# A change to a kernel

A Trainium2 kernel in raw Bass. Each change is traced through the code before it is run; then its result is given, and at the end why.

## The inputs

From the reference program:

~~~python
D_MODEL = 2048
BATCH = 1
SEQ = 512
DEPTH = 1
D_MIX = D_MODEL
WIDTH_A = D_MIX // 2
WIDTH_B = D_MIX - WIDTH_A
CHUNK = 128
HEADS_A = 8
DH_A = WIDTH_A // HEADS_A
HEADS_B = 16
DH_B = WIDTH_B // HEADS_B
Q_BLOCK = 128
EPS = 1e-6
SPLIT_SIZES = (WIDTH_A, WIDTH_A, WIDTH_A, WIDTH_B, WIDTH_B, WIDTH_B, WIDTH_B, HEADS_B)
D_IN = sum(SPLIT_SIZES)
DEPTH_2 = 2
GRID_W = 64
CTX_LEN = 256
GLA_HEADS = 4
GLA_DK = 256
GLA_DV = 256
GLA_KEY_W = GLA_HEADS * GLA_DK
GLA_VAL_W = GLA_HEADS * GLA_DV
GLA_GATE_RANK = 16
GLA_TAU = 16.0
GLA_CHUNK = 64
CONV_W = D_MODEL // 2
CONV_K = 3
POOL_W = D_MODEL
POOL_WINDOWS = (2, 4, 8, 16)
POOL_GROUP = POOL_W // len(POOL_WINDOWS)
E_SIZES = (GLA_KEY_W, GLA_VAL_W, GLA_GATE_RANK, GLA_GATE_RANK, GLA_KEY_W, GLA_VAL_W,
           CONV_W, CONV_W, CONV_W, CONV_W)
E_IN = sum(E_SIZES)
E_STATE_COLS = GLA_KEY_W + GLA_VAL_W + 2 * GLA_GATE_RANK
E_MIX = GLA_VAL_W + CONV_W
O_IN = 2 * POOL_W
LN_EPS = 1e-5
_drawn_inputs = setup_inputs
def setup_inputs(seed=0):
    out = dict(first_inputs(seed))
    for name, value in second_inputs(seed + 1).items():
        if name != "x":
            out[name + "_2"] = value
    return out
def setup_inputs(seed=0):
    import zlib
    import numpy as np
    out = dict(_drawn_inputs(seed))
    spreads = {}
    factors = {'b_ada': 4.917,
     'ln_v_b': 8.0,
     'ctx_2': 8.0,
     'c_ctx_2': 8.0,
     'b_ada_2': 6.424,
     'w_gate_f_2': 8.0,
     'b_gate_f_2': 8.0,
     'w_gate_b_2': 8.0,
     'b_gate_b_2': 8.0,
     'gla_norm_w_2': 47.913,
     'pool_scale_2': 46.305}
    for name, (base, spread) in spreads.items():
        noise = np.random.default_rng([zlib.crc32(name.encode()), seed]).standard_normal(out[name].shape)
        drawn = base * np.exp(spread * noise) if base else spread * noise
        out[name] = jnp.asarray(drawn.astype(out[name].dtype))
    for name, factor in factors.items():
        out[name] = (out[name] * factor).astype(out[name].dtype)
    return out
~~~

## The kernel

This version passes the check below. Parts that the changes do not touch are left out, as marked.

~~~python
import numpy as np
import concourse.bass as bass
from concourse import mybir
P = 128
D = 2048
S = 512
SC = 256
KT = D // P
GC = 512
NT = S // P
NTC = SC // P
EPS, LN_EPS = 1e-6, 1e-5
ALPHA = float(np.float32(4.0 ** 0.25))
TAU = 16.0
HEADS_A, HEADS_B, DH_B = 8, 16, 64
GLA_HEADS, DK = 4, 256
GRID_R, GRID_W = 8, 64
LEVELS = (64, 32, 16, 8, 4, 2, 1)
RING = 4
RAW = 4
NEG = -1.0e30
B1, E_IN = "w_in", "w_in_e_2"
def plan():
    g = []
    def add(name, w, col, n, mode, operand, kt=KT, tile0=0, tok=S, width=GC):
# ... lines 26 to 49 left out
    for i in range(4):
        g.append(dict(name="pool", i=i, n=4, w=f"w_pool_2.{i}", col=0, width=GC, mode="T", operand=6,
                      kt=4, tile0=4 * i, tok=S, part=None))
    add("wo3", "w_out_o_2", 0, 4, "T", 7)
    first = {}
# ... lines 55 to 65 stand in the diff
            part += 1
    return g, first, total
GROUPS, FIRST, CHUNKS = plan()
DVE_EVAC = ("wo1", "wo2", "wo3", "xp", "pool")
N_START = 8
VEC = {}
# ... lines 72 to 74 left out
    VEC[_n] = _at
# ... lines 76 to 88 left out
def attention_first(k):
    return FIRST[("ua", "ga")[k]]
def level_tiles(n):
    return T_HEAD + sum(T_LEVEL[:n + 1]) if n >= 0 else T_HEAD + n + 1
# ... lines 93 to 98 stand in the diff
AT_CTOK, AT_KC, AT_VC, AT_RC, AT_WGC = 8704, 8704, 10752, 12800, 13056
AT_LAC, AT_TC, AT_STO = 0, 4096, 13056
# ... lines 101 to 103 left out
AT_ROWS, AT_GATE = 2048, 4352
AT_OUT = 8704
ARENA = 17408
class Build:
    def __init__(self, nc, A, out):
        self.nc, self.A, self.out = nc, A, out
# ... lines 110 to 112 left out
        self.op_hi = sb("op_hi", [P, KT, S], f32r)
        self.op_lo = sb("op_lo", [P, KT, S], f32r)
        self.Y = sb("Y", [P, KT, S])
        self.w_raw = sb("w_raw", [P, RAW, 2, GC])
        self.w_hi = sb("w_hi", [P, RING, GC], f32r)
        self.w_lo = sb("w_lo", [P, RING, GC], f32r)
        self.a_raw = sb("a_raw", [P, 2, 2, GC])
        self.acc = sb("acc", [P, 2, 2, GC])
        self.const = sb("const", [P, N_CONST])
        self.masks = sb("masks", [P, 2 * len(LEVELS), P], u8)
        self.vec = sb("vec", [P, NVEC])
        self.mod = sb("mod", [P, 144 + 32])
        self.bf = sb("bf", [P, 1])
        self.small = sb("small", [P, 96])
        self.arena = sb("arena", [P, ARENA])
        self.ps = nc.alloc_psum_tensor("ps", [P, 8, GC], f32)
# ... lines 129 to 132 left out
        self.tri_le = c[:, 6 * P:7 * P]
        self.restart = c[:, 7 * P:7 * P + S]
        self.x_sp = nc.dram_tensor("x_spill", (P, KT, S), f32, kind="Internal").ap()
        self.f_sp = nc.dram_tensor("f_spill", (HEADS_B, S), f32, kind="Internal").ap()
        self.s_sp = nc.dram_tensor("state_spill", (P, GLA_HEADS, 4 * DK), f32, kind="Internal").ap()
        self.c_sp = nc.dram_tensor("conv_spill", (P, 2 * GLA_HEADS, 4 * S), f32, kind="Internal").ap()
        self.sems = {}
# ... lines 140 to 146 stand in the diff
            n *= k
        assert word + n <= ARENA, (word, shape)
        v = self.arena[:, word:word + n]
        if len(shape) == 2:
            v = v.rearrange("p (a b) -> p a b", a=shape[0])
        if len(shape) == 3:
            v = v.rearrange("p (a b c) -> p a b c", a=shape[0], b=shape[1])
        return v
    def sem(self, name):
        if name not in self.sems:
            self.sems[name] = self.nc.alloc_semaphore(name)
        return self.sems[name]
    def weight(self, g):
        name, _, part = g["w"].partition(".")
# ... lines 161 to 166 stand in the diff
    return 12 <= part < 20
TMP_USERS = ("ua", "ga", "gb", "egb")
def tmp_uses(n):
    return sum(x["name"] in TMP_USERS for x in GROUPS[:n])
def sync_program(B, sp):
    A, sem, at = B.A, B.sem, B.at
# ... lines 173 to 193 left out
    vector("ln_g", A["ln_g_2"].rearrange("l (k p) -> (l k) p", p=P))
    vector("ln_b", A["ln_b_2"].rearrange("l (k p) -> (l k) p", p=P))
    vector("gla_w", cut(A["gla_norm_w_2"][0]))
    vector("conv", A["conv_w_2"][0].rearrange("t (k p) -> (t k) p", p=P))
# ... lines 198 to 224 stand in the diff
        sp.dma_start(B.w_raw[:, slot, :, 0:g["width"]],
                     B.weight(g)[:, tiles, g["col"]:g["col"] + g["width"]]).then_inc(B.w_in[slot], 16)
    def modulation(n, m):
        part, o = GROUPS[n]["part"], ordinal(n)
        if part is None:
            return
# ... lines 231 to 236 stand in the diff
    def stream(n, middle=None):
        pairs = GROUPS[n]["kt"] // 2
        before = n and GROUPS[n - 1]["part"] is not None
        if GROUPS[n]["part"] is None and not before and not middle and pairs == 8 and GROUPS[n]["name"] != "egb":
# ... lines 241 to 261 left out
            sp.wait_ge(sem("spilled"), 16 * (1 + ("wo1", "wo2", "wo3").index(GROUPS[n]["name"])))
# ... lines 263 to 266 left out
    def attention_turn(r, k):
# ... lines 268 to 273 left out
        for m in range(KT // 2):
            slot = (g["kc"] // 2 + m) % RAW
# ... lines 276 to 296 left out
    def head_turn(i):
        g = GROUPS[FIRST["beside"]]
        for m in range(KT):
            slot = (g["kc"] // 2 + m) % RAW
            sp.wait_ge(sem("lo_done"), i * 32 + (g["kc"] + 2 * m - 2 * RAW + 2))
            col = g["col"] + m // 8 * GC
# ... lines 303 to 318 left out
    def conv_loads(i, m):
# ... lines 320 to 324 left out
        if 0 <= j < 8:
            if j >= CONV_SLOTS:
                sp.wait_ge(sem("conv_done"), j - CONV_SLOTS + 1)
            src = B.c_sp.rearrange("p (v h) (t s) -> p v (h t) s", v=4, t=4)
# ... lines 329 to 336 stand in the diff
    for n, name in enumerate(names):
        g = GROUPS[n]
        if name == "beside":
# ... lines 340 to 343 left out
            continue
        if name in ("ua", "ga"):
            if g["i"] == 0:
# ... lines 347 to 357 stand in the diff
            sp.wait_ge(sem("f_summed"), 1)
            sp.dma_start(B.f_sp, B.arena[96:112, AT_F:AT_F + S]).then_inc(sem("f_spilled"), 16)
            sp.wait_ge(sem("f_spilled"), 16)
            for b in range(NT):
# ... lines 362 to 365 left out
        if name == "wo1" and g["i"] == 3:
            sp.dma_start(at(AT_CTOK, NTC, D), A["ctx_2"][0].rearrange("(n p) d -> p n d", p=P)).then_inc(sem("ctx_in"), 16)
# ... lines 368 to 370 left out
    for t in range(NT):
        sp.wait_ge(sem("out_rows"), t + 1)
        sp.dma_start(B.out[0, t * P:(t + 1) * P, :], at(AT_OUT, 2, D)[:, t % 2, :]).then_inc(sem(f"out_done_{t % 2}"), 16)
    for k in range(2):
        sp.wait_ge(sem(f"out_done_{k}"), 16 * NT // 2)
def gate_weights(B, sp, dst, cols, signal):
    for d, (w, b) in enumerate((("w_gate_f_2", "b_gate_f_2"), ("w_gate_b_2", "b_gate_b_2"))):
        sp.dma_start(dst[16 * d:16 * d + 16, d, :], B.A[w][0][:, cols]).then_inc(signal, 16)
# ... lines 379 to 387 stand in the diff
    pool.wait_ge(B.bank_free[n % 2], n // 2 + 1)
    nc.gpsimd.memset(at(AT_WGC, 1, 2048)[0:33, 0, :], 0.0)
# ... lines 390 to 399 left out
def scalar_program(B, act):
    nc, sem, at, ps, Y = B.nc, B.sem, B.at, B.ps, B.Y
    ACT = mybir.ActivationFunctionType
    f32 = mybir.dt.float32
    Act = nc.scalar.activation
    def high_tile(c, width):
        raw, fill = c // 2 % RAW, c // (2 * RAW)
        if c % 2 == 0:
            act.wait_ge(B.w_in[raw], 16 * (fill + 1))
        if c >= RING:
            act.wait_ge(sem("w_used"), c - RING + 1)
        Act(B.w_hi[:, c % RING, 0:width], B.w_raw[:, raw, c % 2, 0:width], ACT.Copy).then_inc(sem("hi_done"), 1)
    def step(n, t):
        c, k, width = GROUPS[n]["kc"], GROUPS[n]["kt"], GROUPS[n]["width"]
        after = GROUPS[n + 1]["width"] if n + 1 < len(GROUPS) else 0
# ... lines 415 to 418 left out
    def ahead(n):
        c, k, width = GROUPS[n]["kc"], GROUPS[n]["kt"], GROUPS[n]["width"]
        after = GROUPS[n + 1]["width"] if n + 1 < len(GROUPS) else 0
# ... lines 422 to 435 left out
            high_tile(GROUPS[n]["kc"] + 4 + t, GC)
# ... lines 437 to 446 left out
            Act(B.op_hi[:, t, 0:tok], src(t), ACT.Copy).then_inc(sem("op_high"), 1)
            if 4 <= t < 4 + early(first_use(operand)):
                step(first_use(operand), t - 4)
    def from_mod(operand, tok=S, m=None):
        def src(t):
            if m is not None and t % 4 == 0 and t < 12:
                gains(m, t // 4 + 1)
            act.wait_ge(sem("modulated"), modulated(operand) + t + 1)
            return at(TMP, 4, S)[:, t % 4, 0:tok]
        split_hi(operand, src, tok)
    def from_y(operand, first=0, tiles=KT):
# ... lines 458 to 460 left out
    def norm(m, chunks=4):
        sqr = at(AT_SQ, 2, 2048)
        for j in range(4):
            if m >= 2:
                act.wait_ge(sem("centred"), 4 * (m - 2) + j + 1)
            elif m == 1:
                n = FIRST["wo1"] + j
                act.wait_ge(B.bank_free[n % 2], n // 2 + 1)
            if m == 0:
                act.wait_ge(sem("x_turned"), 4 * j + 4)
            k = 4 * m + j
            if j >= 2:
                act.wait_ge(sem("squares_summed"), k - 1)
# ... lines 474 to 491 stand in the diff
                last = Act(Y[:, t, :], Y[:, t, :], ACT.Copy, scale=scale)
            else:
                b = VEC["ln_b"] + 16 * (m - 2) + t
                last = Act(Y[:, t, :], Y[:, t, :], ACT.Identity, scale=scale, bias=B.vec[:, b:b + 1])
        last.then_inc(sem("scaled"), 1)
    act.wait_ge(sem("columns"), 1)
    Act(B.vec[:, :], ps[:, 0, 0:NVEC], ACT.Copy)
    nc.scalar.drain()
    Act(B.vec[:, 0:48], B.vec[:, 0:48], ACT.Silu).then_inc(sem("vec_ready"), 1)
# ... lines 501 to 508 stand in the diff
            if i == 0:
                gla_scalar(B, act)
            continue
        if name in ("ua", "ga"):
# ... lines 513 to 518 stand in the diff
            ahead(n)
        bank = 4 * (n % 2)
        free = B.bank_free[n % 2]
# ... lines 522 to 529 stand in the diff
            act.wait_ge(sem("bf_in"), 16)
            Act(f, ps[96:112, bank, :], ACT.Identity, bias=B.bf[96:112, :]).then_inc(free, 1)
# ... lines 532 to 535 left out
            nc.scalar.drain()
            Act(f2, f2, ACT.Ln, bias=1.0).then_inc(sem("f_log"), 1)
# ... lines 538 to 543 stand in the diff
        if name == "v":
            Act(at(AT_V, NT, 1024)[:, :, i * GC:(i + 1) * GC], banks, ACT.Copy).then_inc(free, 1)
            if i == 1:
                nc.scalar.drain()
                act.wait_ge(sem("value_normed"), 2)
                act.wait_ge(sem("mixing"), HEADS_A)
        if name in TMP_USERS:
            act.wait_ge(sem("tmp_free"), tmp_uses(n) + 1)
            Act(at(TMP, 4, S), banks, ACT.Silu).then_inc(sem("tmp_full"), 1)
            nc.scalar.drain().then_inc(free, 1)
# ... lines 554 to 558 left out
        if name == "cr":
            Act(B.arena[0:32, AT_RC:AT_RC + SC], ps[0:32, bank, 0:SC], ACT.Copy).then_inc(free, 1)
            norm(1)
        if name == "ck":
            Act(at(AT_KC, NTC, 1024)[:, :, i * GC:(i + 1) * GC], ps[:, bank:bank + 2, :], ACT.Copy).then_inc(free, 1)
# ... lines 564 to 602 left out
def modulated(operand):
    return MOD_OPERANDS[operand]
def attention_scalar(B, act, k):
    nc, sem, at, ps, Y = B.nc, B.sem, B.at, B.ps, B.Y
    ACT = mybir.ActivationFunctionType
    Act = nc.scalar.activation
    logit, p_t = at(AT_LOGIT, 2, S), at(AT_PT, 2, S)
    kc = GROUPS[attention_first(k)]["kc"]
# ... lines 611 to 657 left out
    nc, sem, at, ps = B.nc, B.sem, B.at, B.ps
    ACT = mybir.ActivationFunctionType
    Act = nc.scalar.activation
# ... lines 661 to 664 left out
    Act(tc, tc, ACT.Exp, scale=-1.0)
    nc.scalar.drain()
    Act(tc, tc, ACT.Ln, bias=1.0).then_inc(sem("ctx_log"), 1)
# ... lines 668 to 673 left out
    nc, sem, at, ps, Y = B.nc, B.sem, B.at, B.ps, B.Y
    ACT = mybir.ActivationFunctionType
    Act = nc.scalar.activation
# ... lines 677 to 679 left out
    first = FIRST["beside"]
    kc = GROUPS[first]["kc"]
# ... lines 682 to 684 left out
    act.wait_ge(sem("part_tile"), KT * ordinal(first))
# ... lines 686 to 711 left out
        Act(tmp, tmp, ACT.Exp, scale=-1.0)
        high_to(6)
        nc.scalar.drain()
        Act(tmp, tmp, ACT.Ln, bias=1.0).then_inc(sem("g_log"), 1)
# ... lines 716 to 750 left out
        Act(at(AT_R, 1, S), at(AT_R, 1, S), ACT.Exp, scale=-0.5).then_inc(sem("o_deviation"), 1)
# ... lines 752 to 754 left out
def tensor_program(B, pe):
    nc, sem, at, ps, Y = B.nc, B.sem, B.at, B.ps, B.Y
    f32 = mybir.dt.float32
    mm = nc.tensor.matmul
    def turn(out, src, rows=P):
        return nc.tensor.transpose(out, src, B.ident[0:rows, 0:rows])
    def reduce_parts(parity, out):
        for v in range(2):
            for j in range(4):
                last = mm(out[:, 4 * v + j:4 * v + j + 1], B.acc[:, parity, v, j * P:(j + 1) * P], B.ones[:, 0:1],
                          start=True, stop=True)
        return last
    def tile_products(g, n, slot, t, taken=None, left=None):
        bank = 4 * (n % 2)
        k = g["tile0"] + t
        first, last_t = t == 0, t == g["kt"] - 1
        hi, lo = B.w_hi[:, slot, :], B.w_lo[:, slot, :]
        if g["mode"] == "T":
            w, tok = g["width"], g["tok"]
            for j in range((w + P - 1) // P):
# ... lines 775 to 778 left out
                    pe.wait_ge(sem("part_taken"), taken)
                dst = ps[0:m, bank + j, 0:tok]
# ... lines 781 to 784 left out
        else:
            for j in range(g["tok"] // P):
                if j == 3 and taken is not None:
                    pe.wait_ge(sem("part_taken"), taken)
                dst = ps[:, bank + j, :]
# ... lines 790 to 805 left out
            tile_products(g, n, (g["kc"] + t) % RING, t, taken if t == 0 else None).then_inc(sem("w_used"), 1)
            if hook and t == 5:
                o = ordinal(n)
                pe.wait_ge(sem("part_tile"), c(KT * o, 2 * KT))
                pe.wait_ge(B.bank_free[(n - 1) % 2], c((n - 1) // 2 + 1, 1))
                reduce_parts((o - 1) % 2, ps[:, 4 * ((n + 1) % 2) + 3, :]).then_inc(sem("part_summed"), 1)
# ... lines 812 to 820 left out
    def norm_squares(m):
        sqr = at(AT_SQ, 2, 4, S)
        for j in range(4):
# ... lines 824 to 826 left out
            last.then_inc(sem("squares_summed"), 1)
# ... lines 828 to 832 left out
        last = turn(ps[:, 0, r * P:r * P + k], rows[0:k, r, :], k)
    last.then_inc(sem("columns"), 1)
    pe.wait_ge(sem("x_in"), 16)
    x_tok = at(AT_X_TOK, NT, D)
    for t in range(KT):
        if t >= 4:
            pe.wait_ge(sem("x_turned"), t - 3)
# ... lines 840 to 843 left out
    for h in range(HEADS_A):
# ... lines 845 to 853 stand in the diff
        if pairs == 1:
            group(first)
            group(first + 1)
        else:
            with pe.Fori(0, pairs) as r:
# ... lines 859 to 869 stand in the diff
    run(F["wo1"], 1)
    run(F["wo1"] + 2, 1)
    pe.wait_ge(sem("ctx_in"), 16)
    c_tok = at(AT_CTOK, NTC, D)
    for n in range(F["cr"] - 2, F["cr"]):
        pe.wait_ge(B.bank_free[n % 2], n // 2 + 1)
    for t in range(KT):
        if t >= 4:
            pe.wait_ge(sem("modulated"), modulated(2) + t - 3)
# ... lines 879 to 881 left out
    pe.wait_ge(sem("modulated"), modulated(2) + KT)
# ... lines 883 to 903 left out
    run(F["wo3"], 2)
    norm_sums(3)
    norm_squares(3)
# ... lines 907 to 927 stand in the diff
        last.then_inc(sem("mixing"), 1)
    pe.wait_ge(sem("mixed"), HEADS_A)
    pe.sem_inc(sem("scores"), 1)
    pe.sem_inc(sem("pv"), 2)
    pe.sem_inc(sem("p_turned"), 2)
    pe.sem_inc(sem("o_turned"), 2)
def attention_tensor(B, pe, k, tile_products):
    nc, sem, at, ps = B.nc, B.sem, B.at, B.ps
    mm = nc.tensor.matmul
# ... lines 937 to 939 left out
    with pe.Fori(0, 2) as i:
        def tile(t):
            pe.wait_ge(sem("lo_done"), i * 16 + (g["kc"] + t + 1))
            def left(bank):
                pe.wait_ge(sem("gate_left"), i * 4 + (8 * k + bank + 1))
            tile_products(g, 0, (g["kc"] + t) % RING, t, left=left if t == 0 else None).then_inc(sem("w_used"), 1)
# ... lines 946 to 951 left out
        for s in range(18):
            if s < 16:
                pair, half, b = s // 8, s // 4 % 2, s % 4
# ... lines 955 to 983 left out
def context_tensor(B, pe):
    nc, sem, at, ps = B.nc, B.sem, B.at, B.ps
    mm = nc.tensor.matmul
    for n in (FIRST["cv"], FIRST["cv"] + 1):
# ... lines 988 to 994 stand in the diff
            for c in range(2):
                last = mm(ps[:, 4 * d + 2 * t + c, :], r_c[0:33, t * P:(t + 1) * P], wg[0:33, d, c * GC:(c + 1) * GC],
# ... lines 997 to 1019 left out
def gla_tensor(B, pe, tile_products):
    nc, sem, at, ps = B.nc, B.sem, B.at, B.ps
    mm = nc.tensor.matmul
# ... lines 1023 to 1028 left out
    pe.wait_ge(sem("part_taken"), ordinal(FIRST["ev"] + 1))
    kc = GROUPS[FIRST["beside"]]["kc"]
# ... lines 1031 to 1109 left out
def vector_program(B, dve):
    nc, sem, at, ps, Y = B.nc, B.sem, B.at, B.ps, B.Y
    ALU, AX = mybir.AluOpType, mybir.AxisListType
    f32 = mybir.dt.float32
    V = nc.vector
    def low_tile(c, width):
        dve.wait_ge(sem("hi_done"), c + 1)
        if c >= RING:
            dve.wait_ge(sem("w_used"), c - RING + 1)
        V.tensor_tensor(B.w_lo[:, c % RING, 0:width], B.w_raw[:, c // 2 % RAW, c % 2, 0:width],
                        B.w_hi[:, c % RING, 0:width].bitcast(f32), ALU.subtract).then_inc(sem("lo_done"), 1)
    def part_tile(n, t, r=0):
        part, o = GROUPS[n]["part"], ordinal(n)
# ... lines 1123 to 1125 left out
            dve.wait_ge(sem("part_tile"), r * 8 + KT * o + t)
        for v, first in enumerate(vectors):
            col = B.vec[:, first + t:first + t + 1] if isinstance(r, int) else B.vec[:, bass.ds(r * 8 + (first + t), 1)]
            sums = B.acc[:, o % 2, v, :]
            last = V.scalar_tensor_tensor(out=sums, in0=B.a_raw[:, t // 2 % 2, t % 2, :], scalar=col, in1=sums,
                                          op0=ALU.mult, op1=ALU.add)
        last.then_inc(sem("part_tile"), 1)
# ... lines 1133 to 1138 left out
        after = GROUPS[n + 1]["width"] if n + 1 < len(GROUPS) else 0
        if t < g["kt"] - 4:
            low_tile(g["kc"] + 4 + t, g["width"])
        elif after:
            low_tile(g["kc"] + 4 + t, after)
# ... lines 1144 to 1149 left out
    def ahead(n):
        g = GROUPS[n]
        c, k, width, part = g["kc"], g["kt"], g["width"], g["part"]
        after = GROUPS[n + 1]["width"] if n + 1 < len(GROUPS) else 0
# ... lines 1154 to 1181 left out
        V.scalar_tensor_tensor(out=v[:, :, 1:], in0=u[:, :, :-1], scalar=tap[0], in1=v[:, :, 1:],
                               op0=ALU.mult, op1=ALU.add)
        V.drain()
        V.scalar_tensor_tensor(out=v[:, :, :-1], in0=u[:, :, 1:], scalar=tap[2], in1=v[:, :, :-1],
                               op0=ALU.mult, op1=ALU.add)
        V.drain()
        V.tensor_tensor(Y[:, 8 + j, :], x[:, 2, :], x[:, 0, :], ALU.mult).then_inc(sem("conv_done"), 1)
    def take_part(part, bank, count):
        dve.wait_ge(sem("part_summed"), count)
        put_part(part, bank[:, 0:4], 4 * part)
        if ctx_part(part):
            put_part(part, bank[:, 4:8], 144 + 4 * (part - 12))
        V.drain().then_inc(sem("part_taken"), 1)
    def put_part(part, sums, col):
        bias = B.vec[:, VEC["b_ada"] + 4 * part:VEC["b_ada"] + 4 * part + 4]
# ... lines 1197 to 1200 left out
    def split_lo(t, src, tok=S, signal=True):
        V.tensor_tensor(B.op_lo[:, t, 0:tok], src, B.op_hi[:, t, 0:tok].bitcast(f32), ALU.subtract)\
            .then_inc(sem("op_tile"), 1)
    def last_use(operand):
        return max(x["kc"] + x["kt"] for x in GROUPS if x["operand"] == operand)
    def modulate(operand, shift, scale, src, tok=S, ready=None):
        if operand:
            dve.wait_ge(sem("w_used"), last_use(operand - 1))
        buf = at(TMP, 4, S)
        base = modulated(operand)
        V.drain()
        n = first_use(operand)
        clear_sums(n)
        for t in range(KT + 2):
            if t < KT:
                if t >= 4:
                    dve.wait_ge(sem("op_tile"), KT * operand + t - 3)
                if ready:
                    ready(t)
                V.tensor_scalar(buf[:, t % 4, 0:tok], src(t), B.mod[:, scale + t:scale + t + 1],
                                B.mod[:, shift + t:shift + t + 1], ALU.mult, ALU.add).then_inc(sem("modulated"), 1)
            if t >= 2:
                u = t - 2
                dve.wait_ge(sem("op_high"), KT * operand + u + 1)
                dve.wait_ge(sem("modulated"), base + u + 1)
                split_lo(u, buf[:, u % 4, 0:tok], tok)
                if 4 <= u < 4 + early(n):
                    step(n, u - 4)
    def split_y(operand):
# ... lines 1230 to 1233 left out
        for t in range(KT):
            dve.wait_ge(sem("op_high"), KT * operand + t + 1)
# ... lines 1236 to 1238 left out
    def norm(m, chunks=4):
        eps = EPS if m < 2 else LN_EPS
        if m >= 2:
            dve.wait_ge(sem("summed"), m - 1)
            for j in range(4):
                y = Y[:, 4 * j:4 * j + 4, :]
# ... lines 1245 to 1302 stand in the diff
            if i == 0:
                gla_vector(B, dve)
            continue
# ... lines 1306 to 1311 stand in the diff
        free = B.bank_free[n % 2]
        banks = ps[:, bank:bank + 4, :]
        if name in DVE_EVAC:
            dve.wait_ge(sem("w_used"), g["kc"] + g["kt"])
            V.drain()
        va = at(AT_VA, NT, 1024)
        if name == "f":
            for k in range(FIRST["va"], FIRST["va"] + 2):
                dve.wait_ge(B.bank_free[k % 2], k // 2 + 1)
# ... lines 1321 to 1329 left out
            V.tensor_scalar(B.small[:, 0:4], mv[:, :, 1], EPS, None, ALU.add).then_inc(sem("value_variance"), 1)
# ... lines 1331 to 1348 left out
        if name == "f":
# ... lines 1350 to 1353 left out
            V.drain()
            V.tensor_tensor_scan(B.arena[96:112, AT_FQ:AT_FQ + S], f, f, 0.0, ALU.add, ALU.min)
# ... lines 1356 to 1361 stand in the diff
                V.tensor_tensor(Y[:, h, :].rearrange("p (b t) -> p b t", t=P),
                                ps[:, h, :].rearrange("p (b t) -> p b t", t=P),
                                at(AT_BS, HEADS_A, P)[:, h:h + 1, :].to_broadcast([P, NT, P]), ALU.add)\
# ... lines 1365 to 1367 left out
        if name in TMP_USERS:
# ... lines 1369 to 1373 left out
            V.tensor_tensor(Y[:, t:t + 4, :], Y[:, t:t + 4, :], at(TMP, 4, S), ALU.mult).then_inc(sem("tmp_free"), 1)
# ... lines 1375 to 1378 left out
        if name in ("wo1", "wo2", "wo3"):
# ... lines 1380 to 1392 left out
            if k:
                V.drain()
                pair = at(AT_SUM, 2, S)
# ... lines 1396 to 1418 left out
            dve.wait_ge(sem("spilled"), 48)
# ... lines 1420 to 1436 left out
def attention_vector(B, dve, k):
    nc, sem, at, ps, Y = B.nc, B.sem, B.at, B.ps, B.Y
    ALU, AX = mybir.AluOpType, mybir.AxisListType
    V = nc.vector
    logit, neg_f, f_col, o_tok = at(AT_LOGIT, 2, S), at(AT_NEGF, 2, S), at(AT_FQ, NT, HEADS_B), at(AT_OTOK, 2, NT, P)
    kc = GROUPS[attention_first(k)]["kc"]
# ... lines 1443 to 1495 left out
    nc, sem, at, ps = B.nc, B.sem, B.at, B.ps
    ALU = mybir.AluOpType
    V = nc.vector
    dve.wait_ge(sem("ctx_log"), 1)
    tc, la, kc = at(AT_TC, 8, GC), at(AT_LAC, 8, GC), at(AT_KC, NTC, 1024)
    for b in range(0, 8, 4):
        V.scalar_tensor_tensor(out=la[:, b:b + 4, :], in0=ps[:, b:b + 4, :], scalar=0.0, in1=tc[:, b:b + 4, :],
                               op0=ALU.min, op1=ALU.subtract)
# ... lines 1504 to 1512 left out
    nc, sem, at, ps, Y = B.nc, B.sem, B.at, B.ps, B.Y
    ALU = mybir.AluOpType
    V = nc.vector
# ... lines 1516 to 1522 left out
    kc = GROUPS[FIRST["beside"]]["kc"]
# ... lines 1524 to 1539 left out
        V.scalar_tensor_tensor(out=tmp, in0=ps[:, 4:8, :], scalar=0.0, in1=tmp, op0=ALU.min, op1=ALU.subtract)
# ... lines 1541 to 1629 left out
    nc, sem, at, Y = B.nc, B.sem, B.at, B.Y
    ALU = mybir.AluOpType
    V = nc.vector
# ... lines 1633 to 1636 left out
    sums = at(AT_ROWS, 4, (GRID_R + 1) * GRID_W).rearrange("p a (r w) -> p a r w", w=GRID_W)
# ... lines 1638 to 1652 left out
        last = V.scalar_tensor_tensor(out=out[:, :, r, :], in0=out[:, :, r, :], scalar=1.0 / (b - a),
                                      in1=g[:, :, r, :], op0=ALU.mult, op1=ALU.subtract)
    last.then_inc(sem("pooled"), 1)
def model_kernel(nc, A, out):
    B = Build(nc, A, out)
# ... lines 1658 to 1676 left out
    row, col = i[:, None], i[None, :]
# ... lines 1678 to 1682 left out
    masks = []
    for h in LEVELS:
        pair = (row // (2 * h) == col // (2 * h)) & (row // h != col // h)
# ... lines 1686 to 1697 left out
    A, feeds = {}, {}
    for name, a in arrays.items():
        feeds[f"in_{name}"] = a
        A[name] = nc.dram_tensor(f"in_{name}", a.shape, mybir.dt.from_np(a.dtype), kind="ExternalInput").ap()
# ... lines 1702 to 1704 left out
~~~

## The check

Each version is built for the chip and then run in the instruction-level simulator with its race detector on. The run must end, and the outputs must be finite and agree with the reference within bounds. A version can fail by a data race, a semaphore race, a deadlock, NaN or inf, wrong values, a read of memory that it has not written, or a refusal by the build. The simulator fills memory that was never written with NaN and refuses most reads of bytes that still belong to an earlier tile. The race detector takes semaphore waits and drains, with what follows from them, as order. Queue order serves between TensorE's matmuls and transposes, except in the row-tile case below; on another engine it does not order a compute instruction's write after an earlier compute instruction's read, whatever the distance. It also counts as data races, when nothing orders them, two engines on one PSUM bank and 32-partition quadrant, reads included; two matmuls from different row tiles of one tiling mode into one bank and quadrant; and two Pool instructions in which different Q7 cores both read or both write the same 16 partitions, the cores being counted from each operand's start partition. A wait on an engine's compute instruction covers its earlier compute instructions. Most reads of SBUF or PSUM bytes last written under another tensor's name are refused, padding included.

## Change 1, to the kernel above

~~~diff
--- before.py
+++ after.py
@@ -55,11 +55,11 @@
     kc = 0
     for n, x in enumerate(g):
         x["kc"] = kc
-        kc += x["kt"]
+        kc += x["kt"] if x["name"] != "va" else 0
         first.setdefault(x["name"], n)
     total = kc
     part = 8
-    for start, count in ((first["va"], 8), (first["gb"], 5), (first["ck"], 1), (first["r"], 6),
+    for start, count in ((first["f"], 7), (first["gb"], 5), (first["ck"], 1), (first["r"], 6),
                          (first["egb"] + 1, 8)):
         for j in range(count):
             g[start + j]["part"] = part
@@ -93,6 +93,8 @@
 N_CONST = 7 * P + S
 TMP = 0
 AT_X_TOK, AT_START, AT_WS_RAW = 0, 8192, 16384
+AT_RSTD_X, AT_PARK = 6144, 6656
+START_RING, SLABS, SLAB = 6, 4, 4
 AT_VA, AT_K, AT_V, AT_WST, AT_BS, AT_F, AT_FQ = 2048, 6144, 10240, 14336, 15360, 16384, 16896
 AT_NEGF, AT_LOGIT, AT_PT, AT_OTOK, AT_QST, AT_KST = 2048, 3072, 4096, 5120, 14336, 15360
 AT_XRES, AT_SQ, AT_RSTD, AT_SUM = 2048, 4096, 8192, 12544
@@ -140,7 +142,8 @@
         self.bank_free = [self.sem("even_banks_free"), self.sem("odd_banks_free")]
         self.w_in = [self.sem(f"weights_in_{i}") for i in range(RAW)]
         self.a_in = [self.sem(f"modulation_in_{i}") for i in range(2)]
-        self.start_in = [self.sem(f"start_in_{i}") for i in range(8)]
+        self.start_in = [self.sem(f"start_in_{i}") for i in range(START_RING)]
+        self.va_in = [self.sem(f"value_weights_in_{i}") for i in range(RAW + 2)]
     def at(self, word, *shape):
         n = 1
         for k in shape:
@@ -161,6 +164,18 @@
         w = self.A[name]
         w = w[0, int(part)] if part else w[0]
         return w.rearrange("(k p) n -> p k n", p=P)
+def va_block(b):
+    slab, m = divmod(b, 4)
+    slot = m if slab < SLABS - 1 or m < 2 else RAW + m - 2
+    fills = sum(va_slot(x) == slot for x in range(b + 1))
+    return m % 2, SLAB * slab + 2 * (m // 2), slot, fills
+def va_slot(b):
+    slab, m = divmod(b, 4)
+    return m if slab < SLABS - 1 or m < 2 else RAW + m - 2
+def va_tile(B, slot, k):
+    return B.w_raw[:, slot, k, :] if slot < RAW else B.a_raw[:, slot - RAW, k, :]
+def slab_input(B, slab):
+    return B.at(TMP if slab % 2 else AT_VA, SLAB, S)
 def ordinal(n):
     return sum(x["part"] is not None for x in GROUPS[:n])
 def ctx_part(part):
@@ -198,27 +213,39 @@
     vector("pool_s", cut(A["pool_scale_2"][0]))
     assert loads == N_ROW_LOADS, loads
     sp.dma_start(B.const[:, :], A["const"]).then_inc(sem("const_in"), 16)
-    ring = at(AT_START, 8, 1024)
-    w_ada = A["w_ada"][0].rearrange("(k p) n -> p k n", p=P)
-    for n in range(64):
-        pair, kt = divmod(n, KT)
-        if n >= 8:
-            sp.wait_ge(sem("acc_step"), start_step(n - 8))
-        sp.dma_start(ring[:, n % 8, :], w_ada[:, kt, pair * 1024:(pair + 1) * 1024]).then_inc(B.start_in[n % 8], 16)
-        if n == 7:
-            sp.dma_start(at(AT_X_TOK, NT, D), A["x"][0].rearrange("(n p) d -> p n d", p=P)).then_inc(sem("x_in"), 16)
+    sp.dma_start(at(AT_X_TOK, NT, D), A["x"][0].rearrange("(n p) d -> p n d", p=P)).then_inc(sem("x_in"), 16)
+    ring = at(AT_START, START_RING, 2, GC)
+    w_ada = A["w_ada"][0].rearrange("(k p) (h n) -> p k h n", p=P, h=3)
+    def value_weights(b):
+        g, kt, slot, fills = va_block(b)
+        if slot < RAW and b >= RAW:
+            sp.wait_ge(sem("va_used"), b - RAW + 1)
+        if slot >= RAW:
+            sp.wait_ge(sem("masks_made"), 1)
+        dst = B.w_raw[:, slot, :, :] if slot < RAW else B.a_raw[:, slot - RAW, :, :]
+        sp.dma_start(dst, B.weight(GROUPS[g])[:, kt:kt + 2, GROUPS[g]["col"]:GROUPS[g]["col"] + GC])\
+            .then_inc(B.va_in[slot], 16)
+    for n in range(SLABS * KT):
+        slab, kt = divmod(n, KT)
+        if n >= START_RING:
+            sp.wait_ge(sem("acc_step"), n - START_RING + 1)
+        sp.dma_start(ring[:, n % START_RING, :, :], w_ada[:, kt, 0:2, slab * GC:(slab + 1) * GC])\
+            .then_inc(B.start_in[n % START_RING], 16)
+        if n == 3:
             sp.dma_start(at(AT_WS_RAW, HEADS_A, P), A["w_s"][0].rearrange("h t s -> t h s")).then_inc(sem("ws_in"), 16)
-            sp.dma_start(B.bf[96:112, :], A["b_f"].rearrange("o h -> h o")).then_inc(sem("bf_in"), 16)
             sp.dma_start(B.a_raw[:, :, :, :].rearrange("p a b c -> p (a b c)")[:, 0:2 * len(LEVELS) * P],
                          A["masks"]).then_inc(sem("masks_in"), 16)
-    sp.wait_ge(sem("x_turned"), KT)
-    sp.dma_start(B.x_sp, B.Y[:, :, :]).then_inc(sem("spilled"), 16)
+        if kt in VALUE_AT:
+            value_weights(4 * slab + VALUE_AT.index(kt))
+    sp.dma_start(B.bf[96:112, :], A["b_f"].rearrange("o h -> h o")).then_inc(sem("bf_in"), 16)
     def spill_stream(m):
-        sp.wait_ge(sem("scaled"), 4 * (m + 1))
+        sp.wait_ge(sem("scaled"), 4 * m)
         sp.dma_start(B.x_sp, B.Y[:, :, :]).then_inc(sem("spilled"), 16)
     def weights(n, m, r=0):
         g = GROUPS[n]
         slot = (g["kc"] // 2 + m) % RAW
+        if g["kc"] + 2 * m < 2 * RAW:
+            sp.wait_ge(sem("va_used"), 4 * (SLABS - 1) + m + 1 if m < 2 else 4 * (SLABS - 2) + m + 1)
         if g["kc"] + 2 * m >= 2 * RAW:
             sp.wait_ge(sem("lo_done"), r * 8 + (g["kc"] + 2 * m - 2 * RAW + 2))
         tiles = slice(2 * m, 2 * m + 2) if isinstance(r, int) else bass.ds(r * 8 + 2 * m, 2)
@@ -231,6 +258,8 @@
         src = A["w_ada"][0] if part < 12 else A["w_ada_2"][(part - 12) // 12]
         src = src.rearrange("(k p) n -> p k n", p=P)
         c = part % 12 * GC
+        if not o and m < 2:
+            sp.wait_ge(sem("va_used"), 4 * SLABS)
         if o or m >= 2:
             sp.wait_ge(sem("part_tile"), KT * o + 2 * m - 2)
         sp.dma_start(B.a_raw[:, m % 2, :, :], src[:, 2 * m:2 * m + 2, c:c + GC]).then_inc(B.a_in[m % 2], 16)
@@ -329,8 +358,7 @@
             sp.dma_start(at(AT_CONV, CONV_SLOTS, 4, S)[:, j % CONV_SLOTS, :, :], src[:, :, j, :])\
                 .then_inc(B.sem(f"conv_in_{j}"), 16)
     middles = {FIRST["r"]: state_stores}
-    sp.wait_ge(sem("masks_made"), 1)
-    sp.wait_ge(sem("acc_step"), start_step(63))
+    sp.wait_ge(sem("acc_step"), SLABS * KT)
     sp.dma_start(at(AT_BS, 1, HEADS_A * P)[:, 0, :],
                  A["b_s"].rearrange("o h t -> o (h t)").to_broadcast([P, HEADS_A * P])).then_inc(sem("bs_in"), 16)
     names = [x["name"] for x in GROUPS]
@@ -347,11 +375,19 @@
                 with sp.Fori(0, 2) as r:
                     attention_turn(r, name == "ga")
             continue
+        if name == "va":
+            continue
         stream(n, middles.get(n))
+        if name == "v" and g["i"] == 1:
+            for m in range(8 - LAG, 8):
+                modulation(n, m)
         if name == "xp" and g["i"] == 0:
             spill_stream(2)
-        if name == "va" and g["i"] == 1:
+        if name == "f":
+            sp.wait_ge(sem("x_turned"), KT)
+            sp.dma_start(B.x_sp, B.Y[:, :, :]).then_inc(sem("spilled"), 16)
             sp.wait_ge(sem("op_tile"), KT)
+            sp.wait_ge(sem("va_used"), 4 * SLABS)
             for r, v in enumerate(("ln_v_g", "ln_v_b")):
                 sp.dma_start(at(TMP, 2, 1024)[:, r, :], A[v].to_broadcast([P, 1024])).then_inc(sem("ln_rows_in"), 16)
         if name == "q" and g["i"] == 0:
@@ -379,9 +415,7 @@
         sp.dma_start(dst[32:33, d, :], B.A[b][0:1, cols]).then_inc(signal, 16)
 N_ROW_LOADS = 12
 LAG = 3
-def start_step(n):
-    pair, kt = divmod(n, KT)
-    return 34 * pair + 2 + 2 * (kt + 1)
+VALUE_AT = (6, 9, 12, 15)
 def pool_program(B, pool):
     nc, sem, at = B.nc, B.sem, B.at
     n = FIRST["wo1"]
@@ -474,18 +508,15 @@
             Act(sqr[:, j % 2, :], Y[:, 4 * j:4 * j + 4, :].rearrange("p a b -> p (a b)"),
                 ACT.Square).then_inc(sem("squared"), 1)
         act.wait_ge(sem("variance"), m + 1)
-        r = at(AT_RSTD, 1, S)[:, 0, :]
+        r = at(AT_RSTD if m else AT_RSTD_X, 1, S)[:, 0, :]
         Act(r, r, ACT.Ln)
         nc.scalar.drain()
         Act(r, r, ACT.Exp, scale=-0.5).then_inc(sem("deviation"), 1)
-        if m == 0:
-            for c in range(4):
-                high_tile(c, GC)
         for j in range(chunks):
             gains(m, j)
     def gains(m, j):
         gain = VEC["norm_g"] if m == 0 else VEC["final_g"] if m == 1 else VEC["ln_g"] + 16 * (m - 2)
-        act.wait_ge(sem("normed"), 4 * m + j + 1)
+        act.wait_ge(sem("normed"), 4 * (m - 1) + j + 1)
         for t in range(4 * j, 4 * j + 4):
             scale = B.vec[:, gain + t:gain + t + 1]
             if m < 2:
@@ -501,8 +532,14 @@
     for t in range(KT):
         act.wait_ge(sem("turned"), t + 1)
         Act(Y[:, t, :], ps[:, 1 + t % 4, :], ACT.Copy).then_inc(sem("x_turned"), 1)
-    norm(0, 1)
-    from_mod(0, m=0)
+    norm(0, 0)
+    for slab in range(SLABS):
+        for t in range(SLAB):
+            k = SLAB * slab + t
+            act.wait_ge(sem("modulated"), k + 1)
+            Act(B.op_hi[:, k, :], slab_input(B, slab)[:, t, :], ACT.Copy).then_inc(sem("op_high"), 1)
+    for c in range(4):
+        high_tile(c, GROUPS[FIRST["f"]]["width"])
     for n, g in enumerate(GROUPS):
         name, i = g["name"], g["i"]
         if name == "beside":
@@ -513,6 +550,16 @@
             if i == 0:
                 attention_scalar(B, act, name == "ga")
             continue
+        if name == "va":
+            va = at(AT_VA, NT, 1024)[:, :, i * GC:(i + 1) * GC]
+            if i == 0:
+                act.wait_ge(sem("va_used"), 4 * SLABS)
+                Act(va, ps[:, 0:4, :], ACT.Gelu).then_inc(B.bank_free[0], 1)
+            else:
+                Act(va[:, 0:3, :], ps[:, 4:7, :], ACT.Gelu)
+                act.wait_ge(sem("parked"), SLABS)
+                Act(va[:, 3, :], at(AT_PARK, S), ACT.Gelu).then_inc(B.bank_free[1], 1)
+            continue
         if name == "egb":
             conv_ahead(n)
         else:
@@ -522,8 +569,6 @@
         if name not in DVE_EVAC:
             act.wait_ge(sem("w_used"), g["kc"] + g["kt"])
         banks = ps[:, bank:bank + 4, :]
-        if name == "va":
-            Act(at(AT_VA, NT, 1024)[:, :, i * GC:(i + 1) * GC], banks, ACT.Gelu).then_inc(free, 1)
         if name == "f":
             f = B.arena[96:112, AT_F:AT_F + S]
             f2 = B.arena[96:112, AT_FQ:AT_FQ + S]
@@ -538,6 +583,8 @@
             act.wait_ge(sem("value_variance"), 1)
             Act(B.small[:, 0:4], B.small[:, 0:4], ACT.Sqrt).then_inc(sem("value_deviation"), 1)
         if name == "q":
+            if i == 0:
+                act.wait_ge(sem("spilled"), 16)
             Act(Y[:, 8 + 4 * i:12 + 4 * i, :], banks, ACT.Copy, scale=DH_B ** -0.5).then_inc(free, 1)
         if name == "k":
             Act(at(AT_K, 8, S)[:, 4 * i:4 * i + 4, :], banks, ACT.Copy).then_inc(free, 1)
@@ -845,9 +892,36 @@
         last = turn(ps[:, 5 + h // 4, h % 4 * P:(h % 4 + 1) * P], at(AT_WS_RAW, HEADS_A, P)[:, h, :])
     last.then_inc(sem("ws_turned"), 1)
     norm_squares(0)
-    for p in range(4):
-        pe.wait_ge(sem("acc_step"), 34 * (p + 1))
-        reduce_parts(p % 2, ps[:, 0, 8 * p:8 * p + 8]).then_inc(sem("start_summed"), 1)
+    def reduce_slab(slab):
+        pe.wait_ge(sem("acc_step"), KT * (slab + 1))
+        if slab:
+            pe.wait_ge(sem("parked"), slab)
+        else:
+            pe.wait_ge(sem("variance"), 1)
+        reduce_parts(slab % 2, ps[:, 7, :]).then_inc(sem("start_summed"), 1)
+    def value_product(slab, b, k, j):
+        g, kt, slot, fills = va_block(b)
+        pe.wait_ge(B.va_in[slot], 16 * fills)
+        t = kt + k
+        own = g == 1 and j == 3
+        return mm(ps[:, 4 * g + j, :], slab_input(B, slab)[:, t % SLAB, j * P:(j + 1) * P],
+                  va_tile(B, slot, k), start=t % SLAB == 0 if own else t == 0,
+                  stop=t % SLAB == SLAB - 1 if own else t == KT - 1)
+    pe.wait_ge(sem("ws_masked"), 1)
+    reduce_slab(0)
+    for slab in range(SLABS):
+        for b in (4 * slab + 1, 4 * slab + 3):
+            for k in range(2):
+                pe.wait_ge(sem("modulated"), va_block(b)[1] + k + 1)
+                last = value_product(slab, b, k, 3)
+        last.then_inc(sem("park_summed"), 1)
+        for b in range(4 * slab, 4 * slab + 4):
+            for k in range(2):
+                if slab < SLABS - 1 and b % 4 == 3 and k == 1:
+                    reduce_slab(slab + 1)
+                for j in range(3 if b % 2 else 4):
+                    last = value_product(slab, b, k, j)
+            last.then_inc(sem("va_used"), 1)
     def run(first, pairs):
         beside = lambda n: [GROUPS[k]["part"] is not None for k in (n - 2, n - 1, n)]
         assert all(beside(first + 2 * k) == beside(first) for k in range(pairs))
@@ -859,11 +933,11 @@
                 group(first, r)
                 group(first + 1, r)
     F = FIRST
-    run(F["va"], 1)
     group(F["f"])
-    run(F["q"], 2)
+    run(F["q"], 1)
+    run(F["k"], 1)
     run(F["v"], 1)
-    mixer_tensor(B, pe)
+    mixer_tensor(B, pe, reduce_parts)
     attention_tensor(B, pe, 0, tile_products)
     attention_tensor(B, pe, 1, tile_products)
     run(F["gb"], 1)
@@ -907,21 +981,25 @@
     for t in range(NT):
         for j in range(4):
             k = 4 * t + j
-            pe.wait_ge(sem("scaled"), 4 * 3 + j + 1)
+            pe.wait_ge(sem("scaled"), 4 * 2 + j + 1)
             if k >= 4:
                 pe.wait_ge(sem("out_taken"), k - 3)
             for q in range(4):
                 last = turn(ps[:, k % 4, q * P:(q + 1) * P], Y[:, 4 * j + q, t * P:(t + 1) * P])
             last.then_inc(sem("out_turned"), 1)
-def mixer_tensor(B, pe):
+def mixer_tensor(B, pe, reduce_parts):
     nc, sem, at, ps, Y = B.nc, B.sem, B.at, B.ps, B.Y
     mm = nc.tensor.matmul
     for n in (FIRST["v"], FIRST["v"] + 1):
         pe.wait_ge(B.bank_free[n % 2], n // 2 + 1)
-    pe.wait_ge(sem("part_taken"), ordinal(FIRST["v"] + 1))
+    o = ordinal(FIRST["v"] + 2)
+    pe.wait_ge(sem("part_taken"), o - 1)
+    pe.wait_ge(sem("part_tile"), KT * o)
+    reduce_parts((o - 1) % 2, ps[:, 7, :]).then_inc(sem("part_summed"), 1)
     pe.wait_ge(sem("value_normed"), 2)
-    pe.wait_ge(sem("ws_masked"), 1)
     for h in range(HEADS_A):
+        if h == HEADS_A - 1:
+            pe.wait_ge(sem("part_taken"), o)
         for b in range(NT):
             last = mm(ps[:, h, b * P:(b + 1) * P], at(AT_VA, NT, 1024)[:, b, h * P:(h + 1) * P],
                       at(AT_WST, HEADS_A, P)[:, h, :], start=True, stop=True)
@@ -988,7 +1066,7 @@
         pe.wait_ge(B.bank_free[n % 2], n // 2 + 1)
     pe.wait_ge(sem("part_taken"), ordinal(FIRST["ck"] + 1))
     pe.wait_ge(sem("ctx_gates_in"), 64)
-    pe.wait_ge(sem("normed"), 8)
+    pe.wait_ge(sem("normed"), 4)
     r_c, wg = at(AT_RC, SC), at(AT_WGC, 2, 1024)
     for d in range(2):
         for t in range(NTC):
@@ -1245,58 +1323,110 @@
                 V.scalar_tensor_tensor(out=y, in0=ps[:, 3:4, :].to_broadcast([P, 4, S]), scalar=-1.0 / D, in1=y,
                                        op0=ALU.mult, op1=ALU.add).then_inc(sem("centred"), 1)
         dve.wait_ge(sem("squares_summed"), 4 * m + 4)
-        r = at(AT_RSTD, 1, S)
+        r = at(AT_RSTD if m else AT_RSTD_X, 1, S)
         V.tensor_scalar(r[:, 0, :], ps[:, 7, :], 1.0 / D, eps, ALU.mult, ALU.add).then_inc(sem("variance"), 1)
         dve.wait_ge(sem("deviation"), m + 1)
-        if m == 0:
-            dve.wait_ge(sem("spilled"), 16)
         for j in range(chunks):
             norm_chunk(j)
     def norm_chunk(j):
         y = Y[:, 4 * j:4 * j + 4, :]
         V.tensor_tensor(y, y, at(AT_RSTD, 1, S).to_broadcast([P, 4, S]), ALU.mult).then_inc(sem("normed"), 1)
     V.memset(B.small[:, :], 0.0)
-    ring = at(AT_START, 8, 1024)
-    for pair in range(4):
-        base = 34 * pair
-        if pair >= 2:
-            dve.wait_ge(sem("start_summed"), pair - 1)
-        for v in range(2):
-            V.memset(B.acc[:, pair % 2, v, :], 0.0).then_inc(sem("acc_step"), 1)
-        if pair == 0:
-            dve.wait_ge(sem("vec_ready"), 1)
-        with dve.Fori(0, 2) as r:
-            for s in range(8):
-                dve.wait_ge(B.start_in[s], r * 16 + 16 * (2 * pair + 1))
-                for v in range(2):
-                    dve.wait_ge(sem("acc_step"), r * 16 + (base + 2 * s + v + 1))
-                    sums = B.acc[:, pair % 2, v, :]
-                    V.scalar_tensor_tensor(out=sums, in0=ring[:, s, v * GC:(v + 1) * GC],
-                                           scalar=B.vec[:, bass.ds(r * 8 + (VEC["c"] + s), 1)], in1=sums,
-                                           op0=ALU.mult, op1=ALU.add).then_inc(sem("acc_step"), 1)
-    dve.wait_ge(sem("masks_in"), 16)
-    V.tensor_copy(B.masks[:, :, :].rearrange("p l c -> p (l c)"),
-                  B.a_raw[:, :, :, :].rearrange("p a b c -> p (a b c)")[:, 0:2 * len(LEVELS) * P])\
-        .then_inc(sem("masks_made"), 1)
-    dve.wait_ge(sem("start_summed"), 4)
-    V.tensor_tensor(B.mod[:, 0:32], ps[:, 0, 0:32], B.vec[:, VEC["b_ada"]:VEC["b_ada"] + 32], ALU.add)
-    V.drain()
-    V.tensor_scalar(B.mod[:, 16:32], B.mod[:, 16:32], 1.0, None, ALU.add)
-    dve.wait_ge(sem("ws_turned"), 1)
-    V.tensor_tensor(at(AT_WST, HEADS_A, P), ps[:, 5:7, :].rearrange("p b (h t) -> p (b h) t", t=P),
-                    B.tri_le.unsqueeze(1).to_broadcast([P, HEADS_A, P]), ALU.mult).then_inc(sem("ws_masked"), 1)
-    norm(0, 1)
+    ring = at(AT_START, START_RING, 1024)
+    def accumulate(n):
+        slab, kt = divmod(n, KT)
+        sums = B.acc[:, slab % 2, :, :].rearrange("p v c -> p (v c)")
+        col = B.vec[:, VEC["c"] + kt:VEC["c"] + kt + 1]
+        dve.wait_ge(B.start_in[n % START_RING], 16 * (n // START_RING + 1))
+        x = ring[:, n % START_RING, :]
+        if kt == 0:
+            last = V.tensor_scalar(sums, x, col, None, ALU.mult)
+        else:
+            dve.wait_ge(sem("acc_step"), n)
+            last = V.scalar_tensor_tensor(out=sums, in0=x, scalar=col, in1=sums, op0=ALU.mult, op1=ALU.add)
+        last.then_inc(sem("acc_step"), 1)
+    def slab_columns(slab):
+        dve.wait_ge(sem("start_summed"), slab + 1)
+        k = SLAB * slab
+        bias = B.vec[:, VEC["b_ada"]:VEC["b_ada"] + 32].rearrange("p (v c) -> p v c", v=2)[:, :, k:k + SLAB]
+        mod = B.mod[:, 0:32].rearrange("p (v c) -> p v c", v=2)[:, :, k:k + SLAB]
+        V.tensor_tensor(mod, ps[:, 7, 0:2 * SLAB].rearrange("p (v c) -> p v c", v=2), bias, ALU.add)
+        V.drain()
+        V.scalar_tensor_tensor(out=B.mod[:, 16 + k:16 + k + SLAB], in0=B.mod[:, 16 + k:16 + k + SLAB], scalar=1.0,
+                               in1=B.vec[:, VEC["norm_g"] + k:VEC["norm_g"] + k + SLAB], op0=ALU.add, op1=ALU.mult)
+        V.drain()
+    def slab_normed(slab):
+        if slab >= 2:
+            dve.wait_ge(sem("va_used"), 4 * (slab - 1))
+            dve.wait_ge(sem("op_high"), SLAB * (slab - 1))
+        V.tensor_tensor(slab_input(B, slab), Y[:, SLAB * slab:SLAB * slab + SLAB, :],
+                        at(AT_RSTD_X, 1, S).to_broadcast([P, SLAB, S]), ALU.mult)
+        V.drain()
+    def slab_modulated(slab):
+        x = slab_input(B, slab)
+        for t in range(SLAB):
+            k = SLAB * slab + t
+            V.tensor_scalar(x[:, t, :], x[:, t, :], B.mod[:, 16 + k:17 + k], B.mod[:, k:k + 1],
+                            ALU.mult, ALU.add).then_inc(sem("modulated"), 1)
+    def slab_low(slab, t):
+        k = SLAB * slab + t
+        dve.wait_ge(sem("op_high"), k + 1)
+        dve.wait_ge(sem("modulated"), k + 1)
+        split_lo(k, slab_input(B, slab)[:, t, :])
+    def park(slab):
+        dve.wait_ge(sem("park_summed"), slab + 1)
+        x = at(AT_PARK, S)
+        if slab == 0:
+            last = V.tensor_copy(x, ps[:, 7, :])
+        else:
+            last = V.tensor_tensor(x, x, ps[:, 7, :], ALU.add)
+        V.drain().then_inc(sem("parked"), 1)
+    dve.wait_ge(sem("vec_ready"), 1)
+    for n in range(SLABS * KT):
+        slab, kt = divmod(n, KT)
+        accumulate(n)
+        if slab == 0:
+            if kt == 9:
+                dve.wait_ge(sem("ws_turned"), 1)
+                V.tensor_tensor(at(AT_WST, HEADS_A, P), ps[:, 5:7, :].rearrange("p b (h t) -> p (b h) t", t=P),
+                                B.tri_le.unsqueeze(1).to_broadcast([P, HEADS_A, P]), ALU.mult).then_inc(sem("ws_masked"), 1)
+            if kt == 11:
+                dve.wait_ge(sem("masks_in"), 16)
+                V.tensor_copy(B.masks[:, :, :].rearrange("p l c -> p (l c)"),
+                              B.a_raw[:, :, :, :].rearrange("p a b c -> p (a b c)")[:, 0:2 * len(LEVELS) * P])\
+                    .then_inc(sem("masks_made"), 1)
+            if kt == 15:
+                dve.wait_ge(sem("squares_summed"), 4)
+                V.tensor_scalar(at(AT_RSTD_X, S), ps[:, 7, :], 1.0 / D, EPS, ALU.mult, ALU.add)\
+                    .then_inc(sem("variance"), 1)
+        else:
+            if n == KT:
+                dve.wait_ge(sem("deviation"), 1)
+                slab_normed(0)
+            if kt == 1:
+                slab_columns(slab - 1)
+                slab_modulated(slab - 1)
+            if kt in (4, 5, 6, 7):
+                slab_low(slab - 1, kt - 4)
+            if kt == 8:
+                park(slab - 1)
+            if kt == 15:
+                slab_normed(slab)
+    slab_columns(SLABS - 1)
+    slab_modulated(SLABS - 1)
+    for t in range(SLAB):
+        slab_low(SLABS - 1, t)
+    park(SLABS - 1)
     def scaled(m):
         def ready(t):
             if t % 4 == 0:
                 if m != 1 and t < 12:
                     norm_chunk(t // 4 + 1)
-                dve.wait_ge(sem("scaled"), 4 * m + t // 4 + 1)
+                dve.wait_ge(sem("scaled"), 4 * (m - 1) + t // 4 + 1)
         return ready
     y_tile = lambda t: Y[:, t, :]
     for c in range(4):
-        low_tile(c, GC)
-    modulate(0, 0, 16, y_tile, ready=scaled(0))
+        low_tile(c, GROUPS[FIRST["f"]]["width"])
     for n, g in enumerate(GROUPS):
         name, i = g["name"], g["i"]
         if name == "beside":
@@ -1306,6 +1436,8 @@
         if name in ("ua", "ga"):
             if i == 0:
                 attention_vector(B, dve, name == "ga")
+            continue
+        if name == "va":
             continue
         ahead(n)
         bank = 4 * (n % 2)
@@ -1356,6 +1488,7 @@
             V.drain()
             V.tensor_scalar(f, B.arena[96:112, AT_FQ:AT_FQ + S], -1.0, None, ALU.mult).then_inc(sem("f_summed"), 1)
         if name == "v" and i == 1:
+            take_part(g["part"], ps[:, 7, :], ordinal(n + 1))
             dve.wait_ge(sem("bs_in"), 16)
             for h in range(HEADS_A):
                 dve.wait_ge(sem("mixing"), h + 1)
~~~

### Trace

1. Hunks in order.
 - `plan()`: `va` adds no kc; the part list's first run goes from `(first["va"], 8)` to `(first["f"], 7)`.
 - Constants: `AT_RSTD_X` 6144, `AT_PARK` 6656, start ring of 6, 4 slabs of 4 tiles.
 - `Build`: `start_in` shrinks to 6, `va_in` gets 6 semaphores.
 - Helpers `va_block`, `va_slot`, `va_tile`, `slab_input`.
 - SP: new start loads, value weights into `w_raw` and `a_raw`, later first spill, `scaled` target lowered, waits on `va_used`, last modulation tiles after `v`.
 - ACT: norm 0 without in-place scaling, slab high copies, Gelu of `va` from banks 0-6 and the park.
 - PE: slab reductions in bank 7, value products in banks 0-7, extra part reduction in the mixer.
 - DVE: unrolled accumulation, slab columns, park, `take_part` for the second `v`.

2. Parts. The old counts are 8+5+1+6+8 = 28, so parts 8 to 35. The new counts are 7+5+1+6+8 = 27, so parts 8 to 34. Which parts are needed? `c = part % 12 * GC` with `(part - 12) // 12` gives 12 parts for `w_ada` and 24 for the two layers of `w_ada_2`, in all 0 to 35. `self.mod` holds 144 = 36*4 columns plus 32 for the context.

3. Does the new start cover an additional part? It loads `w_ada[:, kt, 0:2, slab*GC:(slab+1)*GC]`, with 6144 columns split as h=3. Only h=0 and h=1 are loaded, columns 0 to 4095, which are parts 0 to 7. The old start loaded four pairs of 1024, the same 4096 columns. Nothing replaces the lost part.

4. Does another printed writer reach part 35? `slab_columns` writes `B.mod[:, 0:32]`. `put_part` is given column `4 * part`; with part at most 34 it ends at 139. The context form writes `144 + 4 * (part - 12)` for parts 12 to 19. Columns 140 to 143 have no writer on the printed lines. They are the last 512 channels of the third 2048-wide section of the last layer's modulation, its gate by the shift, scale, gate order. The `wo3` evacuation that consumes them is left out, but the previous plan computed that part and the output needs every gate channel.

5. Start ring. Load n waits `acc_step` n-5, which means step n-6 in the same slot is done: n=6 waits 1, n=31 waits 26, n=63 waits 58. DVE waits fill 16*(n//6+1): n=6 gives 32. The ring occupies 8192 to 14335 and `AT_WST` starts at 14336, so masking at kt 9 does not touch it. Closed.

6. Can value loads and reductions block each other? At n=31 the ring load is issued first, then block 7 waits `va_used` 4. PE reaches that after block 3, whose k=1 follows `reduce_slab(1)`, which needs `acc_step` 32. Load 31 is already out, so DVE gets there. It also needs `parked` 1, which DVE gives at n=24 after `park_summed` 1; that needs `modulated` 4 from n=17 and blocks 1 and 3, loaded at n=9 and n=15. No cycle. Slab 3 issues blocks 14 and 15 into `a_raw` after `masks_made`, without a ring wait.

7. Weight slots. Blocks 12 and 13 use slots 0 and 1, and blocks 10 and 11 are last in slots 2 and 3. `weights` with m=0..3 waits 13, 14, 11, 12, exactly those readers. The first modulation load waits `va_used` 16, after blocks 14 and 15. Every `va` load has its user before overwrite.

8. Bank 7. The squares' sum is read by DVE before `variance`; PE waits for it in `reduce_slab(0)`. `slab_columns` reads after `start_summed` and precedes the `modulated` increments that PE awaits before the park products. Those end at `park_summed`; DVE adds and drains into `parked`, and the next reduction waits on it. Each park group starts with `t % SLAB == 0` and finishes before another use, so the zero region rule as the Trainium skill's PSUM page gives it (a start clears the whole bank's bits on its quadrants) harms no open sum. Banks 0 to 6 each carry one long group.

9. Arena. Slab inputs are TMP 0-2047 and 2048-4095; `RSTD_X` 6144-6655; park 6656-7167. Squares occupy 4096-8191, and the variance is written after `squares_summed` 4. Slab 2 reuses 2048 after `va_used` 4, `op_high` 4, and drains cover DVE's own reads. Gelu into 2048-6143 waits `va_used` 16, which follows `modulated` 16, and DVE issued the low copies of slab 2 before that increment. The park is read before `bank_free[1]`, and the later `k` write follows through PE. These hold.

10. Counts. Norm 0 no longer raises `normed` or `scaled`. `normed` targets use 4*(m-1), the context waits 4 instead of 8, the output waits 4*2+j+1, and spill 2 waits 8. These agree with norms 1, 2, 3 giving four each. `modulated`, `op_high` and `op_tile` still give 16 for operand 0.

11. Spill. x leaves from Y after `x_turned` 16; Y is only read until `q` writes its upper half, and ACT waits `spilled` 16 first. The mixer's lower half is behind that through bank frees.

12. The additional part on `v` 1: SP issues tile pairs 5 to 7 after the stream, PE waits `part_tile` KT*o, writes bank 7 after both `v` banks are free, and head 7 waits `part_taken` o. DVE takes it before the mixer copies. Consistent, but it gives only the seventh part: two hosts left and one was added.

13. How does the missing part show? Counts of `part_tile` and `part_taken` are derived from `ordinal`, so printed waits shrink together and no hang follows. The weights and the bias of part 35 are never applied; `B.mod[:, 140:144]` keeps the NaN fill. The gate multiply or add on the last four tiles then yields NaN, which norm 3 spreads across all channels of every token through the sums. An order or space fault was not found before it.

14. Weighing: the lost part is certain on every schedule. It is an unwritten read by cause, but those bytes lie within a tensor that carries no other tile's data, so NaN in the computation is the expected first sign. The forecast is failure by NaN, with a report as an unwritten read the nearest alternative.

Verdict before the run: it produces NaN or inf (chance of passing: 10 in 100).

### Result

The version read memory that it had not written, or went out of bounds.

~~~text
RuntimeError: Attempt to read data for sbuf tensor mod (id: 17) accessed memory that's uninitialized
~~~

## Why change 1 failed

Another version passed the same check. Against the failing version:

~~~diff
--- before.py
+++ after.py
@@ -59,7 +59,7 @@
         first.setdefault(x["name"], n)
     total = kc
     part = 8
-    for start, count in ((first["f"], 7), (first["gb"], 5), (first["ck"], 1), (first["r"], 6),
+    for start, count in ((first["f"], 7), (first["gb"], 5), (first["ck"], 2), (first["r"], 6),
                          (first["egb"] + 1, 8)):
         for j in range(count):
             g[start + j]["part"] = part
@@ -1064,7 +1064,7 @@
     mm = nc.tensor.matmul
     for n in (FIRST["cv"], FIRST["cv"] + 1):
         pe.wait_ge(B.bank_free[n % 2], n // 2 + 1)
-    pe.wait_ge(sem("part_taken"), ordinal(FIRST["ck"] + 1))
+    pe.wait_ge(sem("part_taken"), ordinal(FIRST["ck"] + 2))
     pe.wait_ge(sem("ctx_gates_in"), 64)
     pe.wait_ge(sem("normed"), 4)
     r_c, wg = at(AT_RC, SC), at(AT_WGC, 2, 1024)
~~~

The rule comes from the message: the simulator refuses a read of `mod` bytes that nothing wrote. The part list decides which bytes get written. From part 8 on, each listed group computes one part. The passing kernel lists 8+5+1+6+8 = 28 groups, parts 8 to 35. The change removes both `va` groups as hosts and adds only the second `v` through `(first["f"], 7)`, so 7+5+1+6+8 = 27 groups reach part 34. The start still makes parts 0 to 7. Part 35, columns 140 to 143, has no writer. Removing the `va` groups moves every part from 8 on to a later host than before, and from part 21 on the hosts are later than in the version that passed: `r` holds 21 to 26 and `egb`+1 onward 27 to 34, against 22 to 27 and 28 to 35. The message names no column, so whether the refused read hit part 35 or a part now late is open; the lost host causes both.

`(first["ck"], 2)` restores 28 parts and puts `r` and `egb` back at 22 and 28, a cure. The raised `part_taken` wait goes with it: the second `ck` now carries a part whose sums must be taken before `context_tensor` writes the banks.

A chip would be harmed: the code never computes part 35, so those gate channels would come from whatever SBUF held.

The trace in hindsight. The cause was found, but the outcome was forecast wrongly. Steps 2 and 3 decide it: 27 parts against 28. False is step 14, "NaN in the computation is the expected first sign", and with it step 13, "yields NaN, which norm 3 spreads": the simulator refused the unwritten read of `mod` itself, so no NaN was reported. The trace also did not follow the shift of the later parts to other groups, so it cannot say that part 35 is read first. Its link to the `wo3` evacuation rests on left-out lines. The result settles that no unseen line initialises all the `mod` columns that are read. The trace named no second fault. The passing version keeps the other hunks, so the checks in steps 5 to 12 stand in the simulator.

To carry over. When a change removes groups that carry side work, recount the hosts against the last part needed and see which host each later part moves to. Treat a read of SBUF columns without a writer as one that this simulator most likely refuses.
